# A change to a kernel

A Trainium2 kernel in raw Bass. Each change is traced through the code before it is run; then its result is given, and at the end why.

## The inputs

From the reference program:

~~~python
D_MODEL = 1024
BATCH = 1
SEQ = 256
DEPTH = 2
BLOCK_Q = 128
EPS = 1e-6
MLA_HEADS = 6
MLA_Q_LORA = 384
MLA_KV_LORA = 256
MLA_NOPE = 64
MLA_ROPE = 32
MLA_V = 64
ROPE_THETA = 10000.0
DSA_HEADS = 5
DSA_DIM = 64
IDX_HEADS = 8
IDX_DIM = 64
DSA_TOPK = 256
SB_HEADS = 5
SB_DIM = 64
REL_BUCKETS = 32
REL_MAX_DIST = 128
D_FF = -(-8 * D_MODEL // (3 * 256)) * 256
PLE_DIM = 256
MIX_WIDTH = MLA_HEADS * MLA_V + DSA_HEADS * DSA_DIM + SB_HEADS * SB_DIM
IN_SPLITS = (MLA_Q_LORA, MLA_KV_LORA, MLA_ROPE,
             DSA_HEADS * DSA_DIM, DSA_DIM, DSA_DIM,
             IDX_HEADS * IDX_DIM, IDX_DIM, IDX_HEADS,
             SB_HEADS * SB_DIM, SB_HEADS * SB_DIM, SB_HEADS * SB_DIM)
D_IN = sum(IN_SPLITS)
N_A = DEPTH // 2
N_B = DEPTH - N_A
HEAD_DIM = 64
MIX_WIDTH_2 = D_MODEL
MEM_HEADS = 4
MEM_WIDTH = MEM_HEADS * HEAD_DIM
MEM_LEN = 256
CONV_CH = MIX_WIDTH_2 - MEM_WIDTH
CONV_K = 3
NSA_HEADS = CONV_CH // HEAD_DIM
NSA_KV_GROUPS = 2
N_BRANCH = 3
CMP_LEN = 32
def setup_inputs(seed=0):
    out = dict(first_inputs(seed))
    for name, value in second_inputs(seed + 1).items():
        if name != "x":
            out[name + "_2"] = value
    return out
def setup_inputs(seed=0):
    import zlib
    import numpy as np
    out = dict(_drawn_inputs(seed))
    spreads = {}
    factors = {'mla_q_norm': 4.439,
     'mla_kv_norm': 2.727,
     'ple_norm': 2.896,
     'b_q_gain_2': 7.959,
     'kv_norm_2': 3.014,
     'k_gain_2': 7.137,
     'cmp_pos_2': 3.652,
     'mem_norm_2': 7.323,
     'mem_q_gain_2': 8.0,
     'mem_k_gain_2': 8.0}
    for name, (base, spread) in spreads.items():
        noise = np.random.default_rng([zlib.crc32(name.encode()), seed]).standard_normal(out[name].shape)
        drawn = base * np.exp(spread * noise) if base else spread * noise
        out[name] = __import__('jax').numpy.asarray(drawn.astype(out[name].dtype))
    for name, factor in factors.items():
        out[name] = (out[name] * factor).astype(out[name].dtype)
    return out
~~~

## The kernel

This version passes the check below. Parts that the changes do not touch are left out, as marked.

~~~python
from contextlib import ExitStack
import numpy as np
import concourse.bass as bass
from concourse import mybir
ALU = mybir.AluOpType
ACT = mybir.ActivationFunctionType
F32 = mybir.dt.float32
F32R = mybir.dt.float32r
AX_X = mybir.AxisListType.X
P = 128
D = 1024
S = 256
# ... lines 13 to 39 left out
PW = 2048
RR = 3
RH = 3
# ... lines 43 to 66 left out
def plan():
# ... lines 68 to 92 left out
    for l in range(DEPTH):
# ... lines 94 to 102 left out
        add(("w_out", l), [sub("w_out_2", l, 2 * i, 2, (0, D)) for i in (range(KD // 2) if l == 0 else W_O)])
# ... lines 104 to 106 left out
PIECES, FIRST = plan()
LANDED = []
for _p, _piece in enumerate(PIECES):
    LANDED.append(16 * len(_piece[4]) + (LANDED[_p - RR] if _p >= RR else 0))
# ... lines 111 to 131 left out
def piece_width(p):
    return PIECES[p][3] * PIECES[p][5]
# ... lines 134 to 184 left out
def bass_two_blocks(nc, weights, x_in, p_in, cols_in, consts_in, onehot_in, tables_in, final_in, mem_in,
                    w2_in, out):
    ctx = ExitStack()
    with ctx:
# ... lines 189 to 192 left out
        raw = sb("raw", [P, RR, PW])
        w_hi = sb("w_hi", [P, RH, PW], F32R)
        w_lo = sb("w_lo", [P, RH, PW], F32R)
# ... lines 196 to 230 left out
        def carver(region, size):
            at = [0]
            def take(*shape):
# ... lines 234 to 236 left out
                assert at[0] <= size, (at[0], size)
# ... lines 238 to 307 left out
        part = take(512)
        act_hid = part.rearrange("p (w n) -> p w n", w=2)
# ... lines 310 to 319 left out
        flatR = [[hT[:, part_, 2 * w:2 * w + 2, :].rearrange("p b s -> p (b s)")[:, 0:480] for w in range(2)]
                 for part_ in range(2)]
# ... lines 322 to 328 left out
        names = """cst_in ident_in col_in onehot_in p_in_s rows_out toep_in out_done hi_ready lo_ready piece_used
# ... lines 330 to 337 left out
            gel_done gel_t rep_done kc_mm kcd_ready vd_ready kct_mm kct_ready gat_done cs_done cl_done ce_done ct_done cte_d cte_a
            a_chain d_chain g_chain kv_half q_half uq_a uq_d ukv_a ukv_d
            tok_a tok_d iq_a blk_done dkk_ready dk_t dk_a rt_d lss_mm lss_in cat_t cat_a cat_d sb_r mk_ready zsq zeroed kvc_ready co_done gel_x gel_sq gel_u gel_e gat_e""".split()
        E = {n: sem(n) for n in names}
        raw_in = [sem(f"raw_in{i}") for i in range(RR)]
# ... lines 343 to 351 left out
                if not self.shifted:
                    return [(self.dst, src)]
                return [(self.dst[0:HD], src[0:HD]), (self.dst[HD:P, :, 0:S - 1], src[HD:P, :, 1:S])]
        def plain(src, c0, blocks, dst, gain=None, bank=None):
            return [Unit([(lambda t, c=c0 + P * (b + j): src[:, t, c:c + P], P) for j in range(2)],
                         dst[:, b:b + 2, :], P, gain, bank=None if bank is None else bank + b // 2)
                    for b in range(0, blocks, 2)]
        def mem_units():
            return [u for l in range(DEPTH)
                    for u in plain(kmem[:, l, :, :], 0, 2, memkT[:, l, :, :], COLS[("mem_k_gain_2", l)])]
        def conv_units():
            return plain(z0, 0, 6, bconv) + plain(z0, 2 * CONV, 6, vconv[:, :, 2:S + 2])
        def mem_query_units():
            return plain(z0, 3 * CONV, 2, mq0, COLS[("mem_q_gain_2", 0)])
        def kv_units():
            out_ = []
            for j in range(4):
                srcs = [(lambda t, j=j, g=g: kd4[:, t, j, g, :], P) for g in range(NSA_G)]
                if j < 2:
                    out_.append(Unit(srcs, cmpT[:, NSA_G * j:NSA_G * j + NSA_G, :], P, shifted=True))
                else:
                    out_.append(Unit(srcs, keysT[:, NSA_G * (j - 2):NSA_G * (j - 1), :], P,
                                     COLS[("k_gain_2", j - 1)]))
            return out_
        def query_units(c):
            if c == 2:
                return plain(z1, B_IN - MEM_W, 2, q8[:, 6:8, :], COLS[("mem_q_gain_2", 1)])
            return plain(z1, 512 * c, 4 - 2 * c, q8[:, 4 * c:4 + 2 * c, :], COLS[("b_q_gain_2", 0)], (4, 7)[c])
        def last_jobs():
            sel, win = nsa_jobs(0), nsa_jobs(1)
            return mem_jobs(1) + [job for a in range(0, NSA_H, 4) for branch in (sel, win) for job in branch[a:a + 4]]
        NL = MEM_H + 2 * NSA_H
        def mem_jobs(l):
            q = mq0 if l == 0 else q8[:, 6:8, :]
            out_ = []
            for a in range(MEM_H):
                rr = slice((a % 2) * 64, (a % 2) * 64 + 64)
                out_.append(Job(q[rr, a // 2, :], memkT[rr, l, a // 2, :],
                                lambda kt, a=a: vmem[:, l, kt, HD * a:HD * a + HD], 1.0, None, CONV + HD * a,
                                causal=False))
            return out_
        def nsa_jobs(which):
            out_ = []
            for a in range(NSA_H):
                rr = slice((a % 2) * 64, (a % 2) * 64 + 64)
                c = (3 + 2 * which) * NSA_G * HD + a // HPG * HD
                out_.append(Job(q8[rr, a // 2, :], keysT[rr, NSA_G * which + a // HPG, :],
                                lambda kt, c=c: kv[:, kt, c:c + HD], 1.0, (Tnsa[:, a, 0:S], Tnsa[:, a, P:S]),
                                HD * a, gate=(a, 1 + which)))
            return out_
        B_IQ, B_IK, B_DK, B_SQ, B_SK, B_S4, B_K4, B_DQ = 0, 4, 5, 6, 8, 10, 11, 12
# ... lines 403 to 410 stand in the diff
        def scores_bank(i):
            return PS[i % 2 if i < MEM_H else 0]
        GROUP_OUT = (1, 2, 3, 4, 6, 9, 10)
        COMP_OUT = (5, 7, 8)
        BESIDE = ((0, 0, 4), (0, 4, 6), (0, 6, 8), (0, 8, 10), (0, 10, 12), (0, 12, 14), (0, 14, 16),
                  (1, 0, 4), (1, 4, 8), (1, 8, 12), (1, 12, 16))
        def mask_at(l):
            two = xT[:, 0, place(("o", l), 2 * W_O[0]), :]
            return two[:, 0:P], two[:, P:2 * P]
        def o_before(head0, i):
            return head0 + max(i - 1, 0)
        class Job:
            def __init__(self, q, k, v, scale, bias, dst, causal=True, selected=None, gate=None):
                self.gate = gate
                self.selected = selected
                self.q, self.k, self.v, self.scale, self.bias, self.dst = q, k, v, scale, bias, dst
                self.causal = causal
        def mla_jobs():
            return [Job(qT[0:QK, a, :], kT[0:QK, a, :], lambda kt, a=a: vmla[:, kt, a, :], QK ** -0.5,
                        (Tdsa[:, DSA_H, 0:S], Tdsa[:, DSA_H, P:S]), VDIM * a) for a in range(MLA_H)]
        def dsa_jobs():
            out_ = []
            for a in range(DSA_H):
                r = slice((a % 2) * 64, (a % 2) * 64 + 64) if a < 4 else slice(64, 128)
                out_.append(Job(allT[r, B_DQ + a // 2 if a < 4 else B_S4, :], allT[r, B_DK, :],
                                lambda kt: tok[:, kt, T_DV:T_DV + HD], HD ** -0.5, None, MIX_DSA + HD * a, selected=a))
            return out_
        ENDS = ([(what, l) for l in range(DEPTH) for what in ("w_o", "ffn1", "ple_gate")]
                + [("w_out", 0), ("ffn2", 0), ("w_out", 1)])
        def last_piece(stage):
            what, l = stage
            k = {"w_o": KD, "ple_gate": KD, "w_out": KD, "ffn1": FF1 // P * 3, "ffn2": FF2 // P * 2}[what]
            return FIRST[stage] + k // 2 - 1
        def groups(jobs):
            return [jobs[i:i + 4] for i in range(0, len(jobs), 4)]
        def spans(t, causal):
            if not causal:
                return t * S, S
            return (0, S) if t == 1 else (S, P)
        @block.sync
        def _(sp):
            sp.dma_start(cst[:, C_ID:C_ID + P], consts_in[:, C_ID:C_ID + P]).then_inc(E["ident_in"], 16)
            sp.dma_start(xrows, x_in.rearrange("(t p) d -> p t d", p=P)).then_inc(E["h_init"], 16)
            sp.dma_start(col[:, :], cols_in).then_inc(E["col_in"], 16)
            def load(p0, p1):
                for p in range(p0, p1):
                    name, layer, k0, nk, ranges, w = PIECES[p]
                    if p >= RR:
                        sp.wait_ge(E["lo_ready"], p - RR + 1)
                    dst = raw[:, p % RR, 0:nk * w].rearrange("p (k n) -> p k n", k=nk)
                    at = 0
                    for c0, wr in ranges:
                        src = weights[name][layer, k0 * P:(k0 + nk) * P, c0:c0 + wr].rearrange("(k p) n -> p k n", p=P)
                        sp.dma_start(dst[:, :, at:at + wr], src).then_inc(raw_in[p % RR], 16)
                        at += wr
            load(0, RR)
# ... lines 467 to 469 left out
            load(RR, RR + 4)
# ... lines 471 to 473 left out
            load(RR + 4, RR + 5)
# ... lines 475 to 477 left out
            for l in range(DEPTH):
# ... lines 479 to 481 left out
                at = FIRST[("ffn1", l)] + 9
                load(RR + 5 if l == 0 else FIRST[("tok", l)], at)
# ... lines 484 to 491 left out
                load(at, FIRST[("tok", l + 1)] if l + 1 < DEPTH else FIRST[("mem_kv", 0)])
            load(FIRST[("mem_kv", 0)], FIRST[("w_out", 1)])
            sp.dma_start(w2[:, :, :, :], w2_in.rearrange("w (j p) d -> p w j d", p=P)).then_inc(E["w2_in"], 16)
            load(FIRST[("w_out", 1)], len(PIECES))
# ... lines 496 to 500 left out
        def _(pool):
# ... lines 502 to 518 left out
            def rsqrt_lora(l):
# ... lines 520 to 522 left out
                for s, w in enumerate((MLA_Q, MLA_KV)):
                    pair = slice(NT * s, NT * s + NT)
# ... lines 525 to 527 left out
                for s in range(2):
                    pair = slice(NT * s, NT * s + NT)
                    i = nc.gpsimd.tensor_tensor(rstd[:, pair], rstd[:, pair], nrs[:, m, :], ALU.mult)
                i.then_inc(E["lrs_ready"], 1)
            def head_rsqrt(c0, m):
                n["hn"] += 1
                pool.wait_ge(E["hn_sq"], n["hn"])
                c = slice(c0, c0 + m)
# ... lines 536 to 549 left out
            def values_apart():
                pool.wait_ge(E["kvc_ready"], 1)
                link(nc.gpsimd.memset(vdiag, 0.0))
                for a in range(NSA_H):
                    rr = slice(32 * (a % 4), 32 * (a % 4) + 32)
                    i = nc.gpsimd.tensor_copy(vdiag[rr, a, :], kvc[rr, NSA_G + a // HPG, :])
                i.then_inc(E["vd_ready"], 1)
            def scaled_units(blocks, spreads):
                pool.wait_ge(E["R_ready"], spreads)
                for c in range(blocks):
                    F = n["F"]
                    pool.wait_ge(E["ff_sg"], F + 1)
                    g = gact[:, c % 2, :].rearrange("p (j s) -> p j s", j=2)
                    nc.gpsimd.tensor_tensor(g, g, spread.unsqueeze(1).broadcast_to([P, 2, S]), ALU.mult
                                            ).then_inc(E["ff_r"], 1)
                    n["F"] += 1
            link(nc.gpsimd.memset(expo[:, :], -0.5))
            norm(("attn", 0))
            for l in range(DEPTH):
                rsqrt_lora(l)
                pool.wait_ge(E["toep_ready"], 3)
                pool.wait_ge(E["m_ready"], l + 1)
                for a in range(DSA_H):
                    J = l * (MLA_H + DSA_H) + MLA_H + a
                    if a >= 2:
                        pool.wait_ge(E["l_done"], NT * (J - 1))
                    nc.gpsimd.tensor_tensor(Tsel[:, a % 2, 0:S], Tdsa[:, a, 0:S], selm[:, 0:S], ALU.add)
                    nc.gpsimd.tensor_tensor(Tsel[:, a % 2, S:384], Tdsa[:, a, P:S], selm[:, S:384],
                                            ALU.add).then_inc(E["tm_ready"], 1)
                norm(("ffn", l))
                scaled_units(FF1 // 256, SPREAD.index(("ffn", l)) + 1)
                norm(("ple", l))
                if l == DEPTH - 1:
                    pool.wait_ge(E["msq_done"], NT)
                    link(nc.gpsimd.tensor_scalar(ms[:, 0:NT], ss[:, 0:NT], 1.0 / D, EPS, ALU.mult, ALU.add))
                    nc.gpsimd.tensor_tensor(mrs[:, :], ms[:, 0:NT], expo[:, 0:NT], ALU.pow).then_inc(E["mrs_ready"], 1)
                m = NORM[("attn", 1) if l == 0 else ("final", 0)]
                sums(m)
                factors(m)
            sums(NORM["mix", 0])
            head_rsqrt(0, DEPTH * NT * MEM_H)
            factors(NORM["mix", 0])
            head_rsqrt(0, NT * MEM_H)
            norm(("mlp", 0))
            scaled_units(FF2 // 256, SPREAD.index(("mlp", 0)) + 1)
            norm(("mix", 1))
            head_rsqrt(0, 2 * NT * NSA_G)
            head_rsqrt(8, NT * MEM_H)
            compressed_rows()
            head_rsqrt(16, NT * 8)
            link(nc.gpsimd.memset(gel4, 0.0))
            nc.gpsimd.memset(kcT, 0.0)
            nc.gpsimd.memset(tflat[:, 0:768], 0.0).then_inc(E["zeroed"], 1)
# ... lines 603 to 608 stand in the diff
            n = dict(chain=0, split=0, tr=4, wide=0, T=0, J=0, B=0, X=0, F=0, G=0, O=0)
            def link(ins):
                n["chain"] += 1
                ins.then_inc(E["a_chain"], 1)
                act.wait_ge(E["a_chain"], n["chain"])
            def split_upto(limit):
                while n["split"] < min(limit, len(PIECES)):
                    p = n["split"]
                    act.wait_ge(raw_in[p % RR], LANDED[p])
                    if p >= RH:
                        act.wait_ge(E["piece_used"], p - RH + 1)
                    nc.scalar.activation(w_hi[:, p % RH, 0:piece_width(p)], raw[:, p % RR, 0:piece_width(p)],
                                         ACT.Copy).then_inc(E["hi_ready"], 1)
                    n["split"] += 1
            def split_half(p, half):
                assert n["split"] == p
                if half == 0:
                    act.wait_ge(raw_in[p % RR], LANDED[p])
                    act.wait_ge(E["piece_used"], p - RH + 1)
                w = piece_width(p) // 2
                i = nc.scalar.activation(w_hi[:, p % RH, w * half:w * half + w], raw[:, p % RR, w * half:w * half + w], ACT.Copy)
                if half:
                    i.then_inc(E["hi_ready"], 1)
                    n["split"] += 1
            def squares(segments, scratch, done):
                for s, seg in enumerate(segments):
                    for t in range(NT):
                        nc.scalar.activation(scratch[t][:, 512 * s:512 * s + seg.shape[2]], seg[:, t, :],
                                             ACT.Square, accum_out=ss[:, NT * s + t:NT * s + t + 1]
                                             ).then_inc(E[done], 1)
            def used(stage, i=0):
                split_upto(FIRST[stage] + i + 1 + RH)
            def low_rank(l, bank, blocks, gain):
                for j, b in enumerate(blocks):
                    nc.scalar.activation(hT[:, 0, b, :], PS[bank][:, S * j:S * j + S], ACT.Copy,
                                         scale=col[:, gain[j]:gain[j] + 1]).then_inc(E["xhi"], 1)
                for j, b in enumerate(blocks):
                    nc.scalar.activation(sqb[:, b, :], PS[bank][:, S * j:S * j + S], ACT.Square).then_inc(E["lsq_done"], 1)
            def index_score():
                X = n["X"]
                act.wait_ge(E["ix_s"], X + 1)
                if X >= 2:
                    act.wait_ge(E["ix_a"], X - 1)
                nc.scalar.activation(Tsel[:, X % 2, :], PS[6 + X % 2][:, 0:384], ACT.Relu).then_inc(E["ix_r"], 1)
                n["X"] += 1
            def stick_abs(i):
                act.wait_ge(E["sb_z"], n["B"] + i + 1)
                nc.scalar.activation(sbL[i], PS[i % 2][:, 0:384], ACT.Abs, scale=HD ** -0.5).then_inc(E["sb_a"], 1)
            def stick_logs():
                act.wait_ge(E["sb_a"], n["B"] + SB_H)
                for i in range(SB_H):
# ... lines 660 to 671 left out
            def mixing(l):
                m = NORM["attn", l] % 2
                first, behind = FIRST["tok", l], FIRST["sq", l]
# ... lines 675 to 723 left out
                for half in range(2):
                    if half:
                        stick_weights(2)
                        act.wait_ge(E["piece_used"], FIRST["uq", l] + 1)
# ... lines 728 to 732 left out
                for half in range(2):
                    if half == 0:
                        act.wait_ge(E["kv_half"], l + 1)
                    else:
                        act.wait_ge(E["piece_used"], FIRST["ukv", l] + 1)
# ... lines 738 to 833 left out
            def wide_evac(stage, width, dst, factor, after_=lambda: None, ahead_=True):
                p = FIRST[stage]
# ... lines 836 to 875 left out
            def mlp(stage, name, blocks, func, gated):
                p = FIRST[stage]
# ... lines 878 to 915 left out
            for l in range(DEPTH):
# ... lines 917 to 926 left out
                p = FIRST[("w_o", l)]
                prepared(("ffn", l), range(KD))
                split_upto(p + 4 + RH)
                act.wait_ge(E["piece_used"], FIRST[("ple_proj", l)] + 1)
# ... lines 931 to 937 left out
                p = FIRST[("ple_gate", l)]
# ... lines 939 to 1015 left out
            def last_heads():
# ... lines 1017 to 1038 left out
                def hidden_units(w):
                    act.wait_ge(E["piece_used"], FIRST[("cmp", w)] + 2)
# ... lines 1041 to 1049 left out
                for i in range(NL):
# ... lines 1051 to 1107 left out
                    for piece, half in HALVES_2.get(i, ()):
                        split_half(FIRST[("w_out", 1)] + piece, half)
                    if i == 25:
                        used(("w_out", 1), 1)
                rounded_pair(4)
                used(("w_out", 1), 2)
# ... lines 1114 to 1116 left out
            wide_evac(("mem_kv", 0), 2 * MEM_W, mkv[0], mrs)
            act.wait_ge(E["gn_in"], 16 * NSA_H)
            for j in range(4):
                turned(j)
            spread_out(("final", 0), ACT.Copy)
            prepared(("mix", 0), range(2))
            turned(4)
            turned(5)
            wide_evac(("mem_kv", 1), 2 * MEM_W, mkv[1], mrs)
            for j in range(6, 9):
                turned(j)
            prepared(("mix", 0), range(2, KD))
            for l in range(DEPTH):
                if l == 0:
                    act.wait_ge(E["kn_ready"], 1)
                    wide_evac(("a_in", 0), A_IN, z0, ("mix", 0))
                    ahead(ACT.Exp)
                    evac_units(mem_units() + conv_units() + mem_query_units())
                    for b in range(6):
                        act.wait_ge(E["conv_y"], b + 1)
                        nc.scalar.activation(xT[:, 0, place(("out", 0), b), :], yconv[:, b, :], ACT.Copy).then_inc(E["xhi"], 1)
                    attention(mem_jobs(0))
                    rounded_T(2, lambda part_, k: xT[:, part_, place(("out", 0), k), :], None, at=6)
                else:
                    last_heads()
                p = FIRST[("w_out", l)]
                split_upto(p + 3 + RH)
                prepared(("mlp", l), range(KD))
                split_upto(p + 4 + RH)
                mlp(("ffn2", l), ("mlp", l), FF2 // 256, ACT.Relu, False)
                if l == 0:
                    for d in range(KD):
                        act.wait_ge(E["h_v"], KD * NORM[("mix", 1)] + d + 1)
                        nc.scalar.activation(xT[:, 0, place(("kv", 1), d), :], h[:, d, :], ACT.Copy,
                                             scale=col[:, COLS[("kv_norm_2", None)] + d:COLS[("kv_norm_2", None)] + d + 1]
                                             ).then_inc(E["xhi"], 1)
                        squared(("mix", 1), d)
        @block.vector
        def _(dve):
            n = dict(chain=0, split=0, x=0, wide=0, T=0, J=0, B=0, X=0, F=0, G=0, O=0, R=0)
            def link(ins):
                n["chain"] += 1
                ins.then_inc(E["d_chain"], 1)
                dve.wait_ge(E["d_chain"], n["chain"])
            def split_upto(limit):
                while n["split"] < min(limit, len(PIECES)):
                    p = n["split"]
                    dve.wait_ge(E["hi_ready"], p + 1)
                    if p >= RH:
                        dve.wait_ge(E["piece_used"], p - RH + 1)
                    w = piece_width(p)
# ... lines 1168 to 1184 stand in the diff
                        dve.wait_ge(E["xhi"], n["x"] + min(k + 2, kn))
                    src = PS[k // 2 % 4][:, (k % 2) * S:(k % 2) * S + S]
                    hi = dst(0, at + k).bitcast(F32)
                    if gain is None:
                        i = nc.vector.tensor_tensor(dst(1, at + k), src, hi, ALU.subtract)
                    else:
                        i = nc.vector.scalar_tensor_tensor(dst(1, at + k), src, col[:, gain[k]:gain[k] + 1], hi,
                                                           op0=ALU.mult, op1=ALU.subtract)
                    i.then_inc(E["xlo"], 1)
                n["x"] += kn
            def rest(gain, use, d):
                n["x"] += 1
                dve.wait_ge(E["xhi"], n["x"])
                at, g = place(use, d), COLS[gain] + d
                nc.vector.scalar_tensor_tensor(xT[:, 1, at, :], h[:, d, :], col[:, g:g + 1], xT[:, 0, at, :].bitcast(F32),
                                               op0=ALU.mult, op1=ALU.subtract).then_inc(E["xlo"], 1)
            def bank_done(stage, q):
                if q < KD // 2 - 1:
                    dve.wait_ge(E["y_done"], (KD // 2 - 1) * ENDS.index(stage) + q + 1)
                else:
                    dve.wait_ge(E["piece_used"], last_piece(stage) + 1)
            def residual(stage, gain, use):
                for q in range(KD // 2):
                    bank_done(stage, q)
                    two = h[:, 2 * q:2 * q + 2, :]
                    nc.vector.tensor_tensor(two, two, PS[4 + q][:, :].rearrange("p (k s) -> p k s", k=2),
                                            ALU.add).then_inc(E["h_v"], 2)
                    if q:
                        rest(gain, use, 2 * q - 2)
                        rest(gain, use, 2 * q - 1)
                rest(gain, use, KD - 2)
                rest(gain, use, KD - 1)
                split_upto(last_piece(stage) + 1 + RH)
            def mean(name):
                m = NORM[name]
                bank = PS[7] if name[0] == "ple" else PS[3]
                dve.wait_ge(E["st_mm"], m + 1)
                nc.vector.tensor_scalar(nms[:, m % 2, :], bank[:, 0:NT], 1.0 / D, EPS, ALU.mult, ALU.add
                                        ).then_inc(E["ms_ready"], 1)
            def on_diagonal(name):
                m = NORM[name]
                dve.wait_ge(E["rstd_ready"], m + 1)
                for t in range(NT):
                    i = nc.vector.tensor_scalar(diag[:, P * t:P * t + P], ident, nrs[:, m % 2, t:t + 1], None, ALU.mult)
                i.then_inc(E["diag_ready"], 1)
            def evac_units(units):
                for u in units:
                    if n["T"] % 2 == 1:
                        dve.wait_ge(E["tt_done"], n["T"] + 1)
                        for dst, src in u.moves(n["T"]):
                            if u.gain is None:
# ... lines 1236 to 1240 left out
            def wide_evac(stage, width, dst, factor, averaged=False, after_=lambda: None, ahead_=True):
                p = FIRST[stage]
# ... lines 1243 to 1264 left out
            def outputs(dsts, J0, factor, gated=None, bank=None):
# ... lines 1266 to 1286 left out
                else:
                    pv = part[:, 0:m * NT * HD].rearrange("p (a t d) -> p a t d", a=m, t=NT)
# ... lines 1289 to 1335 left out
            def used(stage, i=0):
                split_upto(FIRST[stage] + i + 1 + RH)
            def low_rank(l, bank, blocks, gain):
                dve.wait_ge(E["lsq_done"], 5 * l + blocks[-1] + 1)
                for j, b in enumerate(blocks):
                    n["x"] += 1
                    nc.vector.scalar_tensor_tensor(hT[:, 1, b, :], PS[bank][:, S * j:S * j + S], col[:, gain[j]:gain[j] + 1],
                                                   hT[:, 0, b, :].bitcast(F32), op0=ALU.mult, op1=ALU.subtract
# ... lines 1344 to 1396 left out
            def mixing(l):
                m = NORM["attn", l] % 2
                first, behind = FIRST["tok", l], FIRST["sq", l]
# ... lines 1400 to 1464 left out
                for half in range(2):
                    if half:
                        select(1)
                        dve.wait_ge(E["piece_used"], FIRST["uq", l] + 1)
# ... lines 1469 to 1484 left out
                nc.vector.tensor_tensor(x1, r4[0], r4[1], ALU.subtract)
                nc.vector.tensor_tensor(x2, r4[2], r4[3], ALU.add)
                kb = [kr4[:, a, :, :].unsqueeze(2).broadcast_to([P, NT, MLA_H, hf]) for a in range(4)]
                nc.vector.tensor_tensor(kcat[:, :, :, NOPE:NOPE + hf], kb[0], kb[1], ALU.subtract)
                nc.vector.tensor_tensor(kcat[:, :, :, NOPE + hf:QK], kb[2], kb[3], ALU.add).then_inc(E["rope_ready"], 1)
                used(("uq", l))
                for half in range(2):
                    if half == 0:
                        dve.wait_ge(E["kv_half"], l + 1)
                    else:
                        select(2)
                        dve.wait_ge(E["piece_used"], FIRST["ukv", l] + 1)
# ... lines 1497 to 1507 left out
            def heads(l):
# ... lines 1509 to 1536 left out
                def rest_pair(k0):
                    dve.wait_ge(E["xhi"], n["x"] + 2)
                    for k in range(2):
                        at = place(("o", l), k0 + k)
                        nc.vector.tensor_tensor(xT[:, 1, at, :], PS[1][:, S * k:S * k + S], xT[:, 0, at, :].bitcast(F32),
                                                ALU.subtract).then_inc(E["xlo"], 1)
                    n["x"] += 2
                dve.wait_ge(E["piece_used"], FIRST["dq", l] + 1)
# ... lines 1545 to 1558 left out
                nc.vector.tensor_tensor(hT[:, 1, 0:2, :], pT, hT[:, 0, 0:2, :].bitcast(F32), ALU.subtract
# ... lines 1560 to 1589 left out
            def mlp(stage, name, blocks, gated):
                p = FIRST[stage]
                per_up = 2 if gated else 1
                ups, downs = ffn_places(p, blocks, per_up)
                for c in range(blocks):
# ... lines 1595 to 1619 left out
                    nc.vector.tensor_tensor(hT[:, 1, 2 * b:2 * b + 2, :],
                                            hid[:, b, :].rearrange("p (k s) -> p k s", k=2),
                                            hT[:, 0, 2 * b:2 * b + 2, :].bitcast(F32), ALU.subtract
# ... lines 1623 to 1674 left out
            for l in range(DEPTH):
# ... lines 1676 to 1682 left out
                p = FIRST[("ple_gate", l)]
# ... lines 1684 to 1687 left out
                if l == DEPTH - 1:
                    for k in range(KD):
# ... lines 1690 to 1693 left out
                        nc.vector.scalar_tensor_tensor(xT[:, 1, at, :], PS[4 + k // 2][:, (k % 2) * S:(k % 2) * S + S],
                                                       col[:, g:g + 1], xT[:, 0, at, :].bitcast(F32),
                                                       op0=ALU.mult, op1=ALU.subtract).then_inc(E["xlo"], 1)
# ... lines 1697 to 1733 left out
            def last_heads():
# ... lines 1735 to 1759 left out
                def heads_out(bank, dst0, f, adds):
# ... lines 1761 to 1763 left out
                    if adds:
                        pv = part.rearrange("p (a t d) -> p a t d", a=4, t=NT)
# ... lines 1766 to 1789 left out
                def rest_pair(k0):
                    dve.wait_ge(E["xhi"], n["x"] + 2)
                    for k in range(2):
                        at = place(("out", 1), k0 + k)
                        nc.vector.tensor_tensor(xT[:, 1, at, :], PS[1][:, S * k:S * k + S], xT[:, 0, at, :].bitcast(F32),
                                                ALU.subtract).then_inc(E["xlo"], 1)
# ... lines 1796 to 1801 left out
                for i in range(NL):
# ... lines 1803 to 1806 left out
                    if i == 0:
                        dve.wait_ge(E["zsq"], 3)
                        head_sums(16, 16, q8F[:, 0:1024])
                        for w in range(2):
                            dve.wait_ge(E["fhi"], w + 1)
                            nc.vector.tensor_tensor(flatR[1][w], flat[:, w].rearrange("p l g c -> p (l g c)"),
                                                    flatR[0][w].bitcast(F32), ALU.subtract).then_inc(E["flo"], 1)
# ... lines 1814 to 1838 left out
                        link(nc.vector.scalar_tensor_tensor(hfun, hfun, 1 / 0.044715, PS[1][:, 0:120], op0=ALU.add, op1=ALU.mult))
                        nc.vector.tensor_scalar(hfun, hfun, -1120.0, None, ALU.max).then_inc(E["gel_u"], 1)
                        dve.wait_ge(E["gat_done"], 1)
                    if i == 9:
                        dve.wait_ge(E["gel_e"], 1)
                        link(nc.vector.tensor_scalar(hfun, hfun, 1.0, None, ALU.add))
                        link(nc.vector.reciprocal(hfun, hfun))
                        nc.vector.tensor_tensor(hgel, PS[1][:, 0:120], hfun, ALU.mult).then_inc(E["gel_done"], 1)
                    if i == 11:
                        dve.wait_ge(E["kc_mm"], 1)
                        nc.vector.tensor_copy(kvc, PS[1][:, 0:4 * HD].rearrange("p (a d) -> p a d", a=4)
                                              ).then_inc(E["kvc_ready"], 1)
                        dve.wait_ge(E["kvc_ready"], 1)
                        sq2 = part[:, 0:P].rearrange("p (g d) -> p g d", g=NSA_G)
                        link(nc.vector.tensor_tensor(sq2, kvc[:, 0:2, :], kvc[:, 0:2, :], ALU.mult))
                        nc.vector.tensor_reduce(hss[:, 8:8 + NSA_G], sq2, AX_X, ALU.add).then_inc(E["hn_sq"], 1)
                    if i == 12:
                        dve.wait_ge(E["hn_r"], 7)
                        nc.vector.tensor_tensor(kcd.rearrange("p g (u d) -> p g u d", u=2),
                                                kvc[:, 0:2, :].unsqueeze(2).broadcast_to([P, NSA_G, 2, HD]),
                                                hrs[:, 8:10].unsqueeze(2).unsqueeze(3).broadcast_to([P, NSA_G, 2, HD]),
                                                ALU.mult).then_inc(E["kcd_ready"], 1)
                    if i == 13:
                        dve.wait_ge(E["kct_mm"], 1)
                        gcol = COLS[("k_gain_2", 0)]
                        for u in range(2):
                            rr = slice(HD * u, HD * u + HD)
                            k = nc.vector.tensor_scalar(kcT[rr, :, u, :], PS[1][rr, 0:32].rearrange("p (g c) -> p g c", g=NSA_G),
                                                        col[rr, gcol:gcol + 1], None, ALU.mult)
                        k.then_inc(E["kct_ready"], 1)
                    if i == 14:
                        dve.wait_ge(E["cs_done"], 1)
                        L3 = Lc.rearrange("p t a c -> p (t a) c")[:, :, 0:NCMP]
                        link(nc.vector.tensor_tensor(Lc[:, :, :, 0:NCMP],
                                                     PS[1][:, 0:384].rearrange("p (t a c) -> p t a c", t=NT, c=16)
                                                     [:, :, :, 0:NCMP], Tcmp, ALU.add))
                        link(nc.vector.tensor_reduce(cmax, L3, AX_X, ALU.max))
                        nc.vector.tensor_tensor(L3, L3, cmax.unsqueeze(2).broadcast_to([P, NT * NSA_H, NCMP]),
                                                ALU.subtract).then_inc(E["cl_done"], 1)
                    if i == 15:
                        dve.wait_ge(E["ce_done"], 1)
                        link(nc.vector.tensor_reduce(csum, Pc[:, :, 0:NCMP], AX_X, ALU.add))
                        link(nc.vector.reciprocal(csum, csum))
                        cs = csum.rearrange("p (t a) -> p t a", t=NT)
                        link(nc.vector.tensor_tensor(cs, cs, cst[:, C_SEEN:C_SEEN + 2].unsqueeze(2)
                                                     .broadcast_to([P, NT, NSA_H]), ALU.mult))
                    if i in (8, 12, 16, 20, 24):
                        group(i // 4 - 1)
                    if i in (18, 21, 22):
                        compressed_out({18: 0, 21: 4, 22: 8}[i])
                    if i == 19:
# ... lines 1890 to 1899 stand in the diff
                n["G"] += 10
            wide_evac(("mem_kv", 0), 2 * MEM_W, mkv[0], mrs)
            mean(("final", 0))
            on_diagonal(("final", 0))
            dve.wait_ge(E["R_ready"], SPREAD.index(("final", 0)) + 1)
            for d in range(KD):
                g = COLS[GAIN["final", 0]] + d
                nc.vector.scalar_tensor_tensor(h[:, d, :], h[:, d, :], col[:, g:g + 1], spread, op0=ALU.mult,
                                               op1=ALU.mult).then_inc(E["h_v"], 1)
            for d in range(2):
                rest(GAIN["mix", 0], ("mix", 0), d)
            wide_evac(("mem_kv", 1), 2 * MEM_W, mkv[1], mrs)
            for d in range(2, KD):
                rest(GAIN["mix", 0], ("mix", 0), d)
            dve.wait_ge(E["wide_a"], n["wide"])
            dve.wait_ge(E["wide_d"], n["wide"])
            for l in range(DEPTH):
                if l == 0:
                    for m in range(DEPTH):
                        i = nc.vector.tensor_tensor(LbF[:, 512 * m:512 * m + 512].rearrange("p (t d) -> p t d", t=NT),
                                                    mkv[m][:, :, 0:MEM_W], mkv[m][:, :, 0:MEM_W], ALU.mult)
                    link(i)
                    for m in range(DEPTH):
                        i = nc.vector.tensor_reduce(hss[:, 8 * m:8 * m + 8],
                                                    LbF[:, 512 * m:512 * m + 512].rearrange("p (a d) -> p a d", d=HD), AX_X, ALU.add)
                        nc.vector.tensor_copy(vmem[:, m, :, :], mkv[m][:, :, MEM_W:2 * MEM_W])
                    i.then_inc(E["hn_sq"], 1)
                    dve.wait_ge(E["hn_r"], 1)
                    for m in range(DEPTH):
                        i = nc.vector.tensor_tensor(kmem[:, m, :, :].rearrange("p t (a d) -> p t a d", d=HD),
                                                    mkv[m][:, :, 0:MEM_W].rearrange("p t (a d) -> p t a d", d=HD),
                                                    hrs[:, 8 * m:8 * m + 8].rearrange("p (t a) -> p t a", t=NT).unsqueeze(3)
                                                    .broadcast_to([P, NT, MEM_H, HD]), ALU.mult)
                    i.then_inc(E["kn_ready"], 1)
                    wide_evac(("a_in", 0), A_IN, z0, ("mix", 0), True)
                    dve.wait_ge(E["wide_a"], n["wide"])
                    dve.wait_ge(E["wide_d"], n["wide"])
                    nc.vector.memset(vconv[:, :, 0:2], 0.0)
                    u = z0[:, :, 2 * CONV:3 * CONV]
                    nc.vector.tensor_tensor(u, z0[:, :, CONV:2 * CONV], u, ALU.mult).then_inc(E["v_ready"], 1)
                    mq = z0[:, :, 3 * CONV:A_IN]
                    link(nc.vector.tensor_tensor(LbF[:, 0:512].rearrange("p (t d) -> p t d", t=NT), mq, mq, ALU.mult))
                    nc.vector.tensor_reduce(hss[:, 0:8], LbF[:, 0:512].rearrange("p (a d) -> p a d", d=HD), AX_X,
                                            ALU.add).then_inc(E["hn_sq"], 1)
                    dve.wait_ge(E["hn_r"], 2)
                    for t in range(NT):
                        qv = mq[:, t, :].rearrange("p (a d) -> p a d", d=HD)
                        i = nc.vector.scalar_tensor_tensor(qv, qv, HD ** -0.5, hrs[:, 4 * t:4 * t + 4].unsqueeze(2)
                                                           .broadcast_to([P, MEM_H, HD]), op0=ALU.mult, op1=ALU.mult)
                    i.then_inc(E["qn_ready"], 1)
# ... lines 1950 to 1964 left out
                    for b in range(6):
# ... lines 1966 to 1968 left out
                        nc.vector.tensor_tensor(xT[:, 1, at, :], yconv[:, b, :], xT[:, 0, at, :].bitcast(F32),
                                                ALU.subtract).then_inc(E["xlo"], 1)
                    attention(mem_jobs(0))
                    rest_T(2, lambda part_, k: xT[:, part_, place(("out", 0), k), :], None, at=6)
                else:
                    last_heads()
                p = FIRST[("w_out", l)]
                split_upto(p + 2 + RH)
                residual(("w_out", l), GAIN["mlp", l], ("mlp", l))
# ... lines 1978 to 1998 left out
        def _(pe):
            n = dict(x=0, wide=0, T=0, J=0, B=0, X=0, F=0, G=0, O=0, xsr=0)
            def ring(use):
                return lambda part_, k: xT[:, part_, place(use, k), :]
            def hidden(part_, k):
                return hT[:, part_, k, :]
# ... lines 2005 to 2010 left out
            def slot(p):
                nk, w = PIECES[p][3], PIECES[p][5]
                return [r[:, p % RH, 0:nk * w].rearrange("p (k n) -> p k n", k=nk) for r in (w_hi, w_lo)]
            def by_tokens(out_, x, k, t, w, kk, c0, c1, start, stop):
                tok = slice(t * P, t * P + P)
# ... lines 2016 to 2018 left out
            def by_weights(bank, j, x, k, w, kk, c0, start, stop):
                c = slice(c0, c0 + P)
# ... lines 2021 to 2067 left out
            def wide_product(stage, width, use, fresh=True, averaged=None, between_=lambda k: None,
                             after_=lambda: None, releasing=False):
                p, x = FIRST[stage], ring(use)
                for c0 in range(0, width, 512):
# ... lines 2072 to 2076 left out
                    for k in range(KD):
                        kk, nk = k - PIECES[p][2], PIECES[p][3]
                        if kk == 0:
                            pe.wait_ge(E["lo_ready"], p + 1)
# ... lines 2081 to 2119 left out
            def tall_product(stage, use, base, between_=lambda i: None):
                p, x = FIRST[stage], ring(use)
                for i in range(KD // 2):
                    pe.wait_ge(E["lo_ready"], p + i + 1)
# ... lines 2124 to 2131 left out
            def lora_half(stage, k0, kn, base, w, half):
                p = FIRST[stage]
                pe.wait_ge(E["lo_ready"], p + 1)
# ... lines 2135 to 2141 left out
            def mlp(stage, name, blocks, gated):
                p = FIRST[stage]
# ... lines 2144 to 2146 left out
                def up(c):
# ... lines 2148 to 2159 left out
                    for which in range(per_up):
                        q = ups[c] + which
                        pe.wait_ge(E["lo_ready"], q + 1)
# ... lines 2163 to 2185 left out
                def down(c, F):
                    q = downs[c]
                    pe.wait_ge(E["lo_ready"], q + 1)
# ... lines 2189 to 2270 left out
            def index_score():
# ... lines 2272 to 2275 left out
                r = slice((a % 2) * 64, (a % 2) * 64 + 64)
# ... lines 2277 to 2282 left out
            def stick_z(l, i):
                r = slice((i % 2) * 64, (i % 2) * 64 + 64)
# ... lines 2285 to 2323 left out
            def mixing(l):
                x = ring(("attn", l))
                at = lambda stage: FIRST[stage, l]
                p = at("tok")
                for k in range(KD):
                    kk, nk = k - PIECES[p][2], PIECES[p][3]
                    if kk == 0:
                        pe.wait_ge(E["lo_ready"], p + 1)
# ... lines 2332 to 2342 left out
                pe.wait_ge(E["lo_ready"], p + 1)
# ... lines 2344 to 2347 left out
                pe.wait_ge(E["lo_ready"], p + 1)
# ... lines 2349 to 2352 left out
                pe.wait_ge(E["lo_ready"], p + 1)
# ... lines 2354 to 2356 left out
                pe.wait_ge(E["lo_ready"], p + 1)
# ... lines 2358 to 2367 left out
                pe.wait_ge(E["lo_ready"], p + 1)
# ... lines 2369 to 2376 left out
                pe.wait_ge(E["lo_ready"], p + 1)
# ... lines 2378 to 2391 left out
                pe.wait_ge(E["lo_ready"], p + 1)
# ... lines 2393 to 2405 left out
                pe.wait_ge(E["lo_ready"], p + 1)
# ... lines 2407 to 2428 left out
                pe.wait_ge(E["lo_ready"], p + 1)
# ... lines 2430 to 2467 left out
            def heads(l):
                jobs = mla_jobs() + dsa_jobs()
                J0, G0, x0 = n["J"], n["G"], n["x"]
                p, x = FIRST["w_o", l], ring(("o", l))
# ... lines 2472 to 2499 left out
                def out_rows(i, u0, u1):
                    if u0 == 0:
                        pe.wait_ge(E["lo_ready"], p + i + 1)
# ... lines 2503 to 2534 left out
                pe.wait_ge(E["lo_ready"], p + 4)
# ... lines 2536 to 2540 left out
            def last_heads():
# ... lines 2542 to 2552 left out
                def hidden_rows(w, half):
                    p = FIRST[("cmp", w)] + half
                    o = PS[(4, 6)[w]][0:NSA_G * NCMP, 0:CMP_HID]
                    pe.wait_ge(E["lo_ready"], p + 1)
# ... lines 2557 to 2571 left out
                p, x = FIRST["w_out", 1], ring(("out", 1))
# ... lines 2573 to 2608 left out
                def out_rows(i, u0, u1):
                    if u0 == 0:
                        pe.wait_ge(E["lo_ready"], p + i + 1)
# ... lines 2612 to 2618 left out
                def compressed(i):
# ... lines 2620 to 2665 left out
                    if i in (18, 20, 22):
                        a = {18: 0, 20: 4, 22: 8}[i]
                        if a == 0:
                            pe.wait_ge(E["cte_a"], 2)
                            pe.wait_ge(E["vd_ready"], 1)
# ... lines 2671 to 2714 left out
                pe.wait_ge(E["lo_ready"], p + 4)
# ... lines 2716 to 2735 left out
            for l in range(DEPTH):
                mixing(l)
                heads(l)
                p = FIRST[("ple_proj", l)]
                pe.wait_ge(E["lo_ready"], p + 1)
# ... lines 2741 to 2789 left out
            for l in range(DEPTH):
                if l == 0:
# ... lines 2792 to 2806 left out
                    tall_product(("w_out", 0), ("out", 0), 4)
# ... lines 2808 to 2813 left out
def kernel(**inputs):
# ... lines 2815 to 2824 left out
    get = {k: _np.asarray(v) for k, v in inputs.items()}
    weights = {w: give(w, get[w] if get[w].ndim == 3 else get[w][None]) for w in _WEIGHTS}
    cols = _np.zeros((P, NCOLS), _np.float32)
    for (name, l), c in COLS.items():
        v = get[name] if l is None else get[name][0, l] if name == "a_conv_w_2" else get[name][l]
# ... lines 2830 to 2835 left out
    tables[:BUCKETS, 0:DSA_H] = get["rel_bias"]
    tables[:BUCKETS, DSA_H + 1:] = get["rel_bias_2"]
    out = nc.dram_tensor("out_0_dram", (S, D), F32, kind="ExternalOutput").ap()
    bass_two_blocks(nc, weights, give("x", get["x"][0]), give("p", get["p"][:, 0].transpose(0, 2, 1)),
                    give("cols", cols), give("consts", constants()), give("onehot", one_hot()),
                    give("tables", tables), give("final", get["final_norm"]),
                    give("mem", get["mem_2"][0]), give("w2", get["cmp_w2_2"]), out)
    r = _run(nc, [arrays], core_ids=[0])
    return r.results[0]["out_0_dram"].reshape(_OUT)
~~~

## The check

Each version is built for the chip and then run in the instruction-level simulator with its race detector on. The run must end, and the outputs must be finite and agree with the reference within bounds. A version can fail by a data race, a semaphore race, a deadlock, NaN or inf, wrong values, a read of memory that it has not written, or a refusal by the build. The simulator fills memory that was never written with NaN and refuses most reads of bytes that still belong to an earlier tile. The race detector takes semaphore waits and drains, with what follows from them, as order. Queue order serves between TensorE's matmuls and transposes, except in the row-tile case below; on another engine it does not order a compute instruction's write after an earlier compute instruction's read, whatever the distance. It also counts as data races, when nothing orders them, two engines on one PSUM bank and 32-partition quadrant, reads included; two matmuls from different row tiles of one tiling mode into one bank and quadrant; and two Pool instructions in which different Q7 cores both read or both write the same 16 partitions, the cores being counted from each operand's start partition. A wait on an engine's compute instruction covers its earlier compute instructions. Most reads of SBUF or PSUM bytes last written under another tensor's name are refused, padding included.

## Change 1, to the kernel above

~~~diff
--- before.py
+++ after.py
@@ -403,8 +403,6 @@
         CATS = [(src, dst, a) for src, dst in ((qcat, qT), (kcat, kT)) for a in range(0, MLA_H, 2)]
         NJ = MLA_H + DSA_H
         HALVES_2 = {9: ((1, 0),), 10: ((1, 1),), 12: ((2, 0),), 13: ((2, 1),), 20: ((3, 0),), 21: ((3, 1),)}
-        QUARTERS_2 = {10: ((1, 0), (1, 1)), 11: ((1, 2),), 13: ((1, 3), (2, 0)), 15: ((2, 1),), 17: ((2, 2), (2, 3)),
-                      22: ((3, 0),), 23: ((3, 1),), 25: ((3, 2),), 26: ((3, 3),)}
         ROWS_2 = 10
         BESIDE_2 = ((0, 0, 2), (0, 2, 4), (0, 4, 6), (0, 6, 8), (0, 8, 10), (0, 10, 11), (0, 11, 12), (0, 12, 13), (0, 13, 14),
                     (0, 14, 16), (1, 0, 4), (1, 4, 7), (1, 7, 10), (1, 10, 13), (1, 13, 16), (2, 0, 3), (2, 3, 6), (2, 6, 8))
@@ -603,6 +601,13 @@
             head_rsqrt(0, NT * 4)
             head_rsqrt(8, NSA_G)
             values_apart()
+            pool.wait_ge(E["vd_ready"], 1)
+            for p in range(FIRST[("w_out", 1)] + 1, FIRST[("w_out", 1)] + 4):
+                pool.wait_ge(E["hi_ready"], p + 1)
+                pool.wait_ge(E["lo_ready"], p)
+                w = piece_width(p)
+                nc.gpsimd.tensor_tensor(w_lo[:, p % RH, 0:w], raw[:, p % RR, 0:w], w_hi[:, p % RH, 0:w].bitcast(F32),
+                                        ALU.subtract).then_inc(E["lo_ready"], 1)
             norm(("mlp", 1))
         @block.scalar
         def _(act):
@@ -1168,17 +1173,9 @@
                     nc.vector.tensor_tensor(w_lo[:, p % RH, 0:w], raw[:, p % RR, 0:w],
                                             w_hi[:, p % RH, 0:w].bitcast(F32), ALU.subtract).then_inc(E["lo_ready"], 1)
                     n["split"] += 1
-            def split_quarter(p, part):
-                assert n["split"] == p
-                if part == 0:
-                    dve.wait_ge(E["hi_ready"], p + 1)
-                    dve.wait_ge(E["piece_used"], p - RH + 1)
-                w = piece_width(p) // 4
-                c = slice(w * part, w * part + w)
-                i = nc.vector.tensor_tensor(w_lo[:, p % RH, c], raw[:, p % RR, c], w_hi[:, p % RH, c].bitcast(F32), ALU.subtract)
-                if part == 3:
-                    i.then_inc(E["lo_ready"], 1)
-                    n["split"] += 1
+            def split_elsewhere(m):
+                n["split"] += m
+                dve.wait_ge(E["lo_ready"], n["split"])
             def rest_T(kn, dst, gain, at=0):
                 for k in range(kn):
                     if k % 2 == 0:
@@ -1890,10 +1887,9 @@
                         rest_pair(0)
                     if i == 23:
                         rest_pair(2)
-                    for piece, part_ in QUARTERS_2.get(i, ()):
-                        split_quarter(FIRST[("w_out", 1)] + piece, part_)
                 group(6)
                 rest_pair(4)
+                split_elsewhere(3)
                 used(("w_out", 1), 2)
                 n["J"] += NL
                 n["O"] += NL
~~~

### Trace

1. The diff, hunk by hunk.
- Hunk 1 removes the table `QUARTERS_2`; `HALVES_2` stays.
- Hunk 2 adds a Pool loop after `values_apart()`. For three pieces it writes `w_lo[:, p % RH, 0:w]` from `raw` and `w_hi`, waits on `vd_ready`, `hi_ready` and `lo_ready`, and increments `lo_ready`.
- Hunk 3 removes `split_quarter` (DVE, waits on `hi_ready` and `piece_used`) and adds `split_elsewhere`, which advances `n["split"]` and waits on `lo_ready`.
- Hunk 4 removes the quarter calls in DVE `last_heads` and adds `split_elsewhere(3)` after `rest_pair(4)`.

2. The loop by hand, with W = `FIRST[("w_out", 1)]` and RR = RH = 3.
- p = W+1: waits `hi_ready >= W+2`, `lo_ready >= W+1`, slot (W+1)%3, `lo_ready` becomes W+2.
- p = W+2: waits W+3 and W+2, slot (W+2)%3, result W+3.
- p = W+3: waits W+4 and W+3, slot W%3, result W+4.

`sub("w_out_2", l, 2 * i, 2, (0, D))` gives 2 × 1024 = 2048 columns, equal to `PW`. The slices are in bounds and no memory is added.

3. Has DVE split piece W before the heads? The removed `split_quarter` carried `assert n["split"] == p` with p = W+1 at head 10. So `n["split"]` is W+1 there, and DVE has already issued the increment to W+1. `split_elsewhere(3)` gives W+4, which is the value the quarters left. `used(("w_out", 1), 2)` then splits up to W+6 as before.

4. Can two engines race on `lo_ready`? Each Pool increment sits behind `pool.wait_ge(E["lo_ready"], p)`, so it follows the one before it, including DVE's for piece W. DVE's next increment, for W+4, sits behind `dve.wait_ge(E["lo_ready"], n["split"])` at W+4. The increments form one chain, and each wait value on PE, SP, Pool and DVE is met by exactly one of them.

5. The removed wait `dve.wait_ge(E["piece_used"], p - RH + 1)` guarded the overwrite of `w_lo` against PE's reads of piece p−3. Is that order lost? `split_half` has `act.wait_ge(E["piece_used"], p - RH + 1)` at half 0, and it increments `hi_ready` on the half-1 copy. Pool's `hi_ready >= p + 1` therefore follows the same `piece_used` value. The same chain carries `act.wait_ge(raw_in[p % RR], LANDED[p])`, so the read of `raw` is ordered after the DMA. A wait on ACT's half-1 copy covers its half-0 copy. The earlier DVE write of that `w_lo` slot precedes `lo_ready >= p`. SP's reload of the `raw` slot waits `lo_ready >= p - RR + 1`, which Pool now raises on completion of its read.

6. Neighbours on Pool. `values_apart` copies 32-partition slices and increments `vd_ready` on the last copy, and `pool.wait_ge(E["vd_ready"], 1)` puts the new instructions after all of them. The new operands start at partition 0 and span 128, so core k serves partitions 16k to 16k+15 throughout. Consecutive subtractions are chained through `lo_ready`. The opening instruction of `norm(("mlp", 1))` is in lines left out.

7. Is there a cycle? The last PE and DVE events that Pool needs before the loop are these.
- `head_rsqrt(8, NSA_G)` needs `hn_sq` from DVE at `i == 11`.
- `values_apart` needs `kvc_ready`, also at `i == 11`, which needs `kc_mm` from PE.

PE first needs `lo_ready >= W+2` in `out_rows(1, 0, ...)`, the entry `(1, 0, 4)` at index 10 of `BESIDE_2`. The removed table finished piece 1 at DVE head 13, piece 2 at head 17 and piece 3 at head 26. The passing version completed, so `kc_mm` comes before PE's wait for W+2: DVE could not have reached head 13 otherwise. Pool thus reaches the loop without needing its own increments. `vd_ready`, which PE awaits at head 18, is raised before the loop.

8. The ACT side. `HALVES_2` raises `hi_ready` to W+2 at head 10, W+3 at head 13 and W+4 at head 21. ACT at head 20 waits `piece_used >= W+1`, meaning piece W has been consumed. Piece W's low part came from DVE. The DMA for p waits `lo_ready >= p - 2`, which is W−1, W and W+1, all raised by DVE. These ACT waits existed before and DVE's quarters depended on them in the same way. DVE now has fewer waits inside the loop, and Pool's next work is `norm(("mlp", 1))`, which comes after the `w_out` product. At `i == 25` ACT's `used(("w_out", 1), 1)` splits W+4 and needs `raw` reloaded after `lo_ready >= W+2`, which Pool supplies. DVE's wait for W+4 after `rest_pair(4)` needs only ACT head 21 and Pool. No cycle appears.

9. Are the operands legal for Pool? All three are in SBUF, so the bar on PSUM for GpSimd does not apply. The inputs are `raw` (its dtype default in `sb` is in lines left out; DVE subtracts it as is) and `w_hi` viewed as F32. The output `w_lo` is declared `F32R`, and PE reads it through `slot(p)`. Does a Pool `tensor_tensor` accept a float32r destination and round as DVE does? The Trainium skill page "DMA: Bandwidth & Descriptors" states that a float32r destination always counts as a cast, so the type is a conversion on write, and that statement concerns DMA only. The Trainium skill page "GPSIMD Engine Reference" states that the ordinary elementwise path computes in fp32, and gives no list of output types. For Pool compute into float32r the Trainium skill does not say. The printed Pool writes (`Tsel`, `gact`, `vdiag`, `kcT`) have their dtypes in lines left out. This question stays open: the printed lines show no violation and do not close it either.

10. Values and names. The expression `raw - w_hi` is unchanged, covers columns 0 to w−1 in one pass instead of four quarters of 512, and writes under the name `w_lo`. The reads of `raw` and `w_hi` use the names under which SP and ACT wrote them. The low part is a small correction, so a rounding difference in it would be far below the size of the weights.

11. Weighing. No race, semaphore ambiguity, cycle or unwritten read follows from the printed lines. The riskiest new access is Pool's overwrite of `w_lo[:, p % RH]` without its own `piece_used` wait. It is closed by `pool.wait_ge(E["hi_ready"], p + 1)` together with `act.wait_ge(E["piece_used"], p - RH + 1)` in `split_half`. The one open risk is a refusal by the build of the float32r output on Pool, which step 9 could not settle. The version is expected to pass, with that refusal as the likeliest alternative.

Verdict before the run: it passes the check (chance of passing: 66 in 100).

### Result

The version passed the check. It also gave the right result on a Trainium2 chip.

## Why change 1 passed

A near version failed with a data race:

~~~text
RaceCondition: Serialization hazard (Pool instruction with Q7 core 0 reading SBUF partitions 32-47 then Pool instruction with Q7 core 2 reading SBUF partitions 32-47): the earlier instruction is Pool instruction #168 and engine Pool is only synchronized with Pool instructions through #158 when the current instruction issues; two Q7 cores both reading, or both writing, the same 16 SBUF partitions at the same time can corrupt data and hang the Pool engine (seen on trn2 hardware). Make the Pool engine wait for the earlier instruction's completion before it issues the current one.
Earlier instruction:
[cut]
~~~

From that version to this one:

~~~diff
--- before.py
+++ after.py
@@ -602,4 +602,5 @@
             head_rsqrt(8, NSA_G)
             values_apart()
+            pool.wait_ge(E["vd_ready"], 1)
             for p in range(FIRST[("w_out", 1)] + 1, FIRST[("w_out", 1)] + 4):
                 pool.wait_ge(E["hi_ready"], p + 1)
~~~

The most fragile place is the join between `values_apart()` and the new Pool loop. The message states the deciding rule: two Q7 cores must not both read, or both write, the same 16 partitions unordered.

`values_apart` copies 32-partition slices, `rr = slice(32 * (a % 4), 32 * (a % 4) + 32)`. Cores count from the operand's start partition, so for start 32 core 0 reads partitions 32-47. The new `tensor_tensor` starts at partition 0 and spans 128, so core 2 reads 32-47. That is the message's pair of cores. The earlier instruction is cut; #168 is likely a `kvc[rr, ...]` copy with `a % 4 == 1`, and the later one likely the first subtraction.

The loop's `hi_ready` and `lo_ready` waits did not cover those copies: Pool was synchronized only through #158. `pool.wait_ge(E["vd_ready"], 1)` closes the gap, because the last copy raises `vd_ready` and the check lets that wait cover the earlier copies. The hazard is real on trn2.

The dropped `piece_used` wait is inherited: Pool's `hi_ready >= p + 1` follows `act.wait_ge(E["piece_used"], p - RH + 1)` in `split_half`. The `lo_ready` increments stay in one chain through `pool.wait_ge(E["lo_ready"], p)` and `split_elsewhere`.

The trace in hindsight. The forecast was right. Step 6 decided it, naming `pool.wait_ge(E["vd_ready"], 1)` after the 32-partition copies, though step 11 ranked the `w_lo` overwrite as riskier. Step 8 holds in "W−1, W and W+1, all raised by DVE": the loads of pieces W+1, W+2 and W+3 wait for those values, which come from the splits of pieces W−2, W−1 and W, and DVE's `split_upto` is the only printed source of `lo_ready` before the new Pool loop. Step 7 rested on PE lines left out and on the passing order; the run ended without deadlock. Step 9's doubt is settled: the build accepted the `F32R` output on Pool, and the chip run gave the right result.

To carry over. When a Pool instruction is added after Pool instructions whose operands start at another partition, count the Q7 cores from each start partition. Check for a wait on the earlier instructions' completion wherever different cores both read or both write the same 16 partitions, even in different tensors.
